# A change to a kernel

A Trainium2 kernel in Tile. Each change is traced through the code before it is run; then its result is given, and at the end why.

## The inputs

From the reference program:

~~~python
D_MODEL = 1024
BATCH = 1
SEQ = 2048
DEPTH = 1
DEC_BATCH = 8
DEC_SEQ = 1
PAST_LEN = 4096
PAGE_SIZE = 128
N_HEADS = 8
N_KV_HEADS = 2
HEAD_DIM = 64
ATTN_WIDTH = N_HEADS * HEAD_DIM
KV_WIDTH = N_KV_HEADS * HEAD_DIM
WINDOW = 128
BLOCK = 128
ROPE_THETA = 10000.0
ATTN_SCALE = HEAD_DIM ** -0.5
CONV_CH = D_MODEL - ATTN_WIDTH
CONV_K = 31
MIX_WIDTH = ATTN_WIDTH + CONV_CH
Q_END = ATTN_WIDTH
K_END = Q_END + KV_WIDTH
V_END = K_END + KV_WIDTH
IN_COLS = V_END + 2 * CONV_CH
D_FF = 2816
FFN_CONV_K = 3
PLE_DIM = 256
EPS = 1e-6
NEG_INF = -1e30
kernel_name = 'hymba_swa_sink_conformer_convffn_step'
_first_inputs = setup_inputs
_narrow_inputs = setup_inputs
~~~

The reference program's inputs, by name, type and shape:

~~~text
x_prompt: float32 [1, 2048, 1024]
x_sample: float32 [8, 1, 1024]
state_attn_k: float32 [1, 8, 128, 2, 64]
state_attn_v: float32 [1, 8, 128, 2, 64]
state_conv: float32 [1, 8, 30, 512]
state_ffn_conv: float32 [1, 8, 2, 2816]
p_prompt: float32 [1, 1, 2048, 256]
p_sample: float32 [1, 8, 1, 256]
norm_mix_g: float32 [1, 1024]
w_in: float32 [1, 1024, 1792]
q_norm_g: float32 [1, 64]
k_norm_g: float32 [1, 64]
attn_sinks: float32 [1, 8]
conv_w: float32 [1, 31, 512]
conv_b: float32 [1, 512]
conv_ln_g: float32 [1, 512]
conv_ln_b: float32 [1, 512]
w_out: float32 [1, 1024, 1024]
norm_ffn_g: float32 [1, 1024]
w_ffn_in: float32 [1, 1024, 5632]
ffn_conv_w: float32 [1, 3, 2816]
ffn_conv_b: float32 [1, 2816]
w_ffn_out: float32 [1, 2816, 1024]
norm_ple_g: float32 [1, 1024]
w_ple_gate: float32 [1, 1024, 1024]
w_ple_proj: float32 [1, 256, 1024]
~~~

## The kernel

This version passes the check below. Parts that the changes do not touch are left out, as marked.

~~~python
from contextlib import ExitStack
import concourse.bass as bass
import concourse.tile as tile
from concourse import mybir
from concourse._compat import with_exitstack
F32 = mybir.dt.float32
F32R = mybir.dt.float32r
BF16 = mybir.dt.bfloat16
AF = mybir.ActivationFunctionType
ALU = mybir.AluOpType
AX = mybir.AxisListType
PS = bass.MemoryType.PSUM
DR = bass.MemoryType.DRAM
DM = 1024
KD = 8
SEQ = 2048
NDEC = 8
HALF = 1024
QT = 512
# ... lines 20 to 23 left out
DFF = 2816
NF = DFF // 128
# ... lines 26 to 28 left out
def hybrid_layer_kernel(ctx: ExitStack, tc: tile.TileContext, I, O):
    nc = tc.nc
    DV, AC, GP, PE, SY = nc.vector, nc.scalar, nc.gpsimd, nc.tensor, nc.sync
# ... lines 32 to 39 left out
    def pool(name, bufs=1, side="left", space=None, reuse="tile"):
        kw = {"space": space} if space is not None else {"side": side}
# ... lines 42 to 44 left out
    const, _ = ctx.enter_context(tc.tile_pool(name="const", bufs=1, side="left")), None
    dram = ctx.enter_context(tc.tile_pool(name="dram", bufs=1, space=DR))
    mixd = [dram.tile([DM, HALF], F32, name="mixA"), dram.tile([DM, HALF + NDEC], F32, name="mixB")]
    glud = [dram.tile([CC, 30 + QT + (NDEC if q == 3 else 0)], F32, name=f"glud{q}") for q in range(4)]
    hd = [[dram.tile([128, HALF + NDEC], F32, name=f"h{i}_{m}") for m in range(KD)] for i in range(2)]
    actd = [dram.tile([128, HALF + NDEC], F32, name=f"actd{f}") for f in range(NF)]
    decd = dram.tile([NDEC, QKV], F32, name="decd")
    agd = [dram.tile([128, 2, 1024], F32, name=f"agd{i}") for i in range(8)]
    mixo = [dram.tile([2, CC, HALF], F32, name=f"mixo{i}") for i in range(2)]
# ... lines 54 to 56 left out
    def cload(name, shape, src):
        t = const.tile(shape, F32, name=name)
        SY.dma_start(t, src)
        return t
    w_pool, _ = ctx.enter_context(tc.tile_pool(name="wst", bufs=2, side="left")), None
    w4 = {}
    class W:
# ... lines 64 to 69 left out
        def add(src, keep=None, first=True):
            W.seq.append(("raw", src, keep) if first else ("hl", keep, None))
        @staticmethod
        def add_pair(g, u):
            W.seq.append(("raw", g, None))
            W.seq.append(("sum", u, None))
            W.seq.append(("a22", None, None))
        @staticmethod
        def load_to(n):
            while W.nload < min(n, len(W.seq)):
                kind, src, _ = W.seq[W.nload]
                if kind in ("raw", "sum"):
                    r = w_pool.tile([128, 1024], F32, tag="raw", bufs=2, name="raw")
                    dst = r.rearrange("p (k n) -> p k n", k=src.shape[1]) if len(src.shape) == 3 else r
                    SY.dma_start(dst, src)
# ... lines 85 to 90 left out
        def topup(ahead=3):
            late, W.stores = W.stores, []
            W.load_to(W.nuse + 2)
            while W.nsplit < min(W.nuse + ahead, len(W.seq)):
                i = W.nsplit
                kind, src, dst = W.seq[i]
                W.load_to(i + 1)
                if kind == "hl":
                    hl = W.whl()
                    SY.dma_start(hl.bitcast(F32), src)
                elif kind == "raw":
                    hl = W.whl()
                    r = W.raws.pop(i)
                    hilo(hl[:, 0], hl[:, 1], r)
                    if dst is not None:
                        W.stores.append((dst, hl))
                    if i + 1 < len(W.seq) and W.seq[i + 1][0] == "sum":
                        W.g = r
                elif kind == "sum":
                    g, u = W.g, W.raws.pop(i)
                    W.g, W.u = None, u
                    a11, a12, a21, a22 = g[:, :512], g[:, 512:], u[:, :512], u[:, 512:]
                    t = w4["pool"].tile([128, 512], F32, tag="s1f", bufs=1, name="s1f")
                    DV.tensor_tensor(t, a21, a22, op=ALU.add)
                    DV.tensor_tensor(a21, a11, a21, op=ALU.subtract)
                    DV.tensor_tensor(a11, t, a11, op=ALU.subtract)
                    DV.tensor_tensor(a12, a12, a11, op=ALU.subtract)
                    s24, s31 = W.whl(), W.whl()
                    hilo(s24[:, 0], s24[:, 1], g)
                    hilo(s31[:, 0, 512:], s31[:, 1, 512:], t)
                    hilo(s31[:, 0, :512], s31[:, 1, :512], a21)
                    hl = (s24, s31)
                else:
                    hl = w4["pool"].tile([128, 2, 512], F32R, tag="w4", bufs=1, name="w4")
                    hilo(hl[:, 0], hl[:, 1], W.u[:, 512:])
                    W.u = None
                W.hls[i] = hl
                W.nsplit += 1
                W.load_to(W.nsplit + 2)
            for dst, hl in late:
                SY.dma_start(dst, hl.bitcast(F32))
        @staticmethod
        def get(k=0):
            assert W.nuse + k in W.hls
            return W.hls[W.nuse + k]
        @staticmethod
        def done(n=1):
            for _ in range(n):
                W.hls.pop(W.nuse)
                W.nuse += 1
    def col(src, c0):
        return src[:, :, c0:c0 + 128]
# ... lines 143 to 146 left out
    for _ in range(2):
        for m in range(KD):
            W.add(col(w_out, m * 128))
    OUTP = [[(0, 512), (512, 512)], [(0, 384), (384, 384), (768, 264)]]
    for half in range(2):
        if half:
            for _ in range(2):
                for m in range(KD):
                    W.add(col(w_out, m * 128))
        for f in range(NF):
            W.add_pair(col(w_ffi, f * 128), col(w_ffi, DFF + f * 128))
        for _ in OUTP[half]:
            for mg in range(2):
                for f in range(0, NF, 2):
                    W.add(w_ffo[f * 128:(f + 2) * 128, mg * 512:(mg + 1) * 512].rearrange("(a p) n -> p a n", p=128))
    for _ in range(4):
        for m in range(KD):
            W.add(col(w_gate, m * 128))
    def mm3(ps, wh, wl, xh, xl, first, last, more=False):
        PE.matmul(ps, wh, xh, start=first, stop=False, skip_group_check=more)
        PE.matmul(ps, wh, xl, start=False, stop=False, skip_group_check=more)
        PE.matmul(ps, wl, xh, start=False, stop=last, skip_group_check=more)
    def mm_tile(ps, hl, R, o, n):
        for k in range(KD):
            mm3(ps, hl[:, 0, k * 128:(k + 1) * 128], hl[:, 1, k * 128:(k + 1) * 128],
                R[k][:, 0, o:o + n], R[k][:, 1, o:o + n], k == 0, k == KD - 1)
    def mm_prod(ps, hl, c0, R, o, n, first):
        for k in range(4):
            w = slice(c0 + k * 128, c0 + (k + 1) * 128)
            mm3(ps, hl[:, 0, w], hl[:, 1, w], R[k][:, 0, o:o + n], R[k][:, 1, o:o + n],
                first and k == 0, k == 3, more=not first)
# ... lines 178 to 183 stand in the diff
    ident = const.tile([128, 128], F32, name="ident")
    neghalf = const.tile([128, 16], F32, name="neghalf")
    GP.memset(neghalf, -0.5)
    ones = const.tile([128, 1], F32, name="ones")
    GP.memset(ones, 1.0)
    oinv = const.tile([128, 128], F32, name="oinv")
    GP.memset(oinv, 1.0 / CC)
    gains = const.tile([128, 3, KD], F32, name="gains")
    cvec = const.tile([128, 4, CK + 3], F32, name="cvec")
    t_p = ctx.enter_context(tc.tile_pool(name="tmp", bufs=2, side="left"))
    conv_p = ctx.enter_context(tc.tile_pool(name="conv", bufs=2, side="right"))
    at_p, at_st = pool("attn")
    for tg, n, bf in (("qn", 640, 1), ("t1", 640, 1), ("sq", 640, 1), ("kd", 256, 1), ("tab", 256, 1), ("vf", 128, 1),
                      ("sig", 520, 1), ("qT", 1024, 1), ("P", 1040, 2)):
        at_p.tile([128, n], F32R if tg == "qT" else F32, tag=tg, bufs=bf, name=f"first_{tg}")
# ... lines 199 to 207 left out
    def load_x(q):
        ts = []
        for t in range(4):
            xt = x_pool.tile([128, DM], F32, tag="x", name="x")
            SY.dma_start(xt, x_p[q * QT + t * 128:q * QT + (t + 1) * 128, :])
            ts.append(xt)
        xq[q] = ts
    def norm_x(q):
        ts = xq[q]
        ss = at_p.tile([128, 4], F32, tag="xs", name="xss")
# ... lines 218 to 236 left out
    def norm_xd():
# ... lines 238 to 241 left out
        ss = at_p.tile([64, 1], F32, tag="xs", name="xdss")
        jk = at_p.tile([64, 128], F32, tag="sq", bufs=1, name="xdj")
        AC.activation(jk, xd, func=AF.Square, accum_out=ss)
# ... lines 245 to 249 left out
        AC.activation(xd, xd, func=AF.Identity, scale=rs)
        T = ttile("xdT")
        PE.transpose(T[:, :64], xd, ident[:64, :64])
        AC.copy(xdT, T[:, :64])
    R1 = {}
    def xn_k(q, k):
        rt = r1_p.tile([128, 2, QT + NDEC], F32R, tag="r1", name="r1")
        g = gains[:, 0, k:k + 1]
# ... lines 258 to 260 left out
        AC.activation(rt[:, 0, :QT], T, func=AF.Identity, scale=g)
        DV.scalar_tensor_tensor(rt[:, 1, :QT], T, g, rt[:, 0, :QT].bitcast(F32), op0=ALU.mult, op1=ALU.subtract)
        if q == 3:
            xk = xdT.rearrange("p (b k) -> p b k", k=KD)[:, :, k]
            AC.activation(rt[:, 0, QT:], xk, func=AF.Identity, scale=g)
            DV.scalar_tensor_tensor(rt[:, 1, QT:], xk, g, rt[:, 0, QT:].bitcast(F32), op0=ALU.mult, op1=ALU.subtract)
        R1[q, k] = rt
# ... lines 268 to 280 left out
    AC.copy(gains.rearrange("p a k -> p (a k)"), T[:, :24])
    W.topup(1)
    for k in range(KD):
        xn_k(0, k)
    W.topup()
# ... lines 286 to 288 left out
    AC.copy(cvec.rearrange("p a k -> p (a k)"), T[:, :136])
# ... lines 290 to 302 left out
    def load_wq(n):
        for k in range(len(wq_raw), min(len(wq_raw) + n, KD)):
# ... lines 305 to 308 left out
    def split_wq():
        k = len(wq)
        if k < KD:
            r = wq_raw[k]
            t = wq_p.tile([128, 2, QKV], F32R, name=f"wq{k}")
            AC.copy(t[:, 0], r[:, :QKV])
            GP.tensor_tensor(t[:, 1], r[:, :QKV], t[:, 0].bitcast(F32), op=ALU.subtract)
            wq.append(t)
# ... lines 317 to 321 left out
    def conv_piece(conv_p, q):
        half, off = divmod(q * QT, HALF)
        co = []
        gi = {}
        def get(c):
            t = conv_p.tile([128, 30 + QT], F32, tag="gi", bufs=2, name="gi")
            if q == 0:
                GP.memset(t[:, 0:30], 0.0)
                SY.dma_start(t[:, 30:], glud[q][c * 128:(c + 1) * 128, 30:30 + QT])
            else:
                SY.dma_start(t, glud[q][c * 128:(c + 1) * 128, 0:30 + QT])
            gi[c] = t
        for c in range(4):
            while (q, c) not in glu_done:
                yield -1
            get(c)
            t = gi.pop(c)
            co.append(conv_p.tile([128, 520], F32, tag="co", bufs=5, name="co")[:, :QT])
            DV.tensor_scalar(co[c], t[:, 0:QT], cvec[:, c, 0:1], cvec[:, c, CK:CK + 1], op0=ALU.mult, op1=ALU.add)
            yield 350
            for i in range(1, CK):
                DV.scalar_tensor_tensor(co[c], t[:, i:i + QT], cvec[:, c, i:i + 1], co[c], op0=ALU.mult, op1=ALU.add)
                yield 610
        yield from layer_norm(conv_p, co, QT, 4, mixd[half], off)
    def layer_norm(conv_p, co, n, ntt, dst, off):
        s = t_p.tile([128, QT], F32, tag="s", bufs=2, name="lns")[:, :n]
        DV.tensor_tensor(s, co[0], co[1], op=ALU.add)
        DV.tensor_tensor(s, s, co[2], op=ALU.add)
        DV.tensor_tensor(s, s, co[3], op=ALU.add)
# ... lines 351 to 354 left out
        AC.copy(mean, T[:, :n])
        yield None
        sq = t_p.tile([128, QT], F32, tag="s", bufs=2, name="lnsq")[:, :n]
        for c in range(4):
            DV.tensor_tensor(co[c], co[c], mean, op=ALU.subtract)
# ... lines 360 to 362 left out
        AC.activation(sq, co[0], func=AF.Square)
        for c in range(1, 4):
            AC.activation(sq2, co[c], func=AF.Square)
            DV.tensor_tensor(sq, sq, sq2, op=ALU.add)
            yield None
        rs = conv_p.tile([128, 4], F32, tag="lnr", name="lnr")
# ... lines 369 to 379 left out
        rb = t_p.tile([128, QT], F32, tag="s", bufs=2, name="lnrb")[:, :n]
# ... lines 381 to 390 left out
    def conv_dec(conv_p, p):
        hist = p.tile([128, 2, CC], F32, tag="st", name="chist")
        src = I["state_conv"][0].rearrange("b t c -> (b t) c").rearrange("(r p) c -> p r c", p=120)
        SY.dma_start(hist[:120], src)
        cur = conv_p.tile([128, 4, 38], F32, tag="cur", bufs=1, name="cur")
        SY.dma_start(cur, glud[3].rearrange("(c p) t -> p c t", p=128)[:, :, 30 + QT - 30:])
        cod = conv_p.tile([128, 4, NDEC], F32, tag="co", bufs=5, name="cod")
        co = [cod[:, c] for c in range(4)]
        yield None
        for c in range(4):
            T = ttile("chT")
            for r in range(2):
                PE.transpose(T[:, r * 120:(r + 1) * 120], hist[:120, r, c * 128:(c + 1) * 128], ident[:120, :120])
            tm = t_p.tile([128, NDEC, 30], F32, tag="s", bufs=2, name="chm")
            DV.tensor_tensor(tm, T[:, :240].rearrange("p (b t) -> p b t", b=NDEC),
                             cvec[:, c, 0:30].unsqueeze(1).to_broadcast([128, NDEC, 30]), op=ALU.mult)
            DV.tensor_reduce(co[c], tm, axis=AX.X, op=ALU.add)
            DV.scalar_tensor_tensor(co[c], cur[:, c, 30:], cvec[:, c, 30:31], co[c], op0=ALU.mult, op1=ALU.add)
            DV.tensor_scalar_add(co[c], co[c], cvec[:, c, CK:CK + 1])
            yield None
        yield from layer_norm(conv_p, co, NDEC, 1, mixd[1], HALF)
        T = ttile("ncT")
        for c in range(4):
            PE.transpose(T[:38, c * 128:(c + 1) * 128], cur[:, c], ident)
        ncv = t_p.tile([38, CC], F32, tag="s", bufs=2, name="ncv")
        AC.copy(ncv, T[:38])
        SY.dma_start(O["new_conv_prompt"][0, 0], ncv[:30])
        SY.dma_start(O["new_conv_sample"][0, :, 29, :], ncv[30:38])
        yield None
    bg_list = []
    step_ns = [0]
    def bg(ns):
        p0 = tc.cur_priority
        while bg_list and ns > 0:
            try:
                c = next(bg_list[0])
            except StopIteration:
                bg_list.pop(0)
                continue
            if c == -1:
                break
            ns -= step_ns[0] if c is None else c
        tc.cur_priority = p0
    vts = {-1: v0}
    def qk_stage(b, pq, pkv):
# ... lines 436 to 446 left out
        for i in range(2):
            GP.tensor_tensor(tab[:r, i].rearrange("p a e d -> p (a e) d"),
                             cs[:r, i].unsqueeze(1).to_broadcast([r, 4, 32]),
                             gtab[:r, i].rearrange("p a e d -> p (a e) d"), op=ALU.mult)
        if b < 16:
            vt = at_p.tile([128, 2, 2, HD], F32R, tag="v", bufs=5, name="v")
            hilo(vt[:, :, 0], vt[:, :, 1], pkv[:, 128:256].rearrange("p (g d) -> p g d", g=2))
            vts[b] = vt
        if b >= 15:
            vf = at_p.tile([128, 128], F32, tag="vf", bufs=1, name="vf")
            AC.copy(vf[:r], pkv[:r, 128:256])
# ... lines 458 to 464 left out
        t1 = at_p.tile([128, 640], F32, tag="t1", bufs=1, name="t1")
# ... lines 466 to 470 left out
        if b == 16:
            DV.tensor_tensor(hv(qn[:r, :512], 8), hv(pq[:r], 8), rs[:r, 0:8].unsqueeze(2).to_broadcast([r, 8, HD]), op=ALU.mult)
            qsrc = qn
        DV.tensor_tensor(hv(qn[:r, 512:], 2), hv(pkv[:r, :128], 2), rs[:r, 8:10].unsqueeze(2).to_broadcast([r, 2, HD]), op=ALU.mult)
        for i, (a, e, h) in enumerate(((0, 512, 8), (512, 640, 2))):
            C = tab[:r, 0, i].rearrange("p e d -> p (e d)").unsqueeze(1).to_broadcast([r, h, HD])
            Sn = tab[:r, 1, i].unsqueeze(1).to_broadcast([r, h, 2, 32])
            src = (qsrc if i == 0 else qn)[:r, a:e]
            DV.tensor_tensor(hv(t1[:r, a:e], h), hv(src, h), C, op=ALU.mult)
            DV.tensor_tensor(sq[:r, a:e].rearrange("p (h e d) -> p h e d", h=h, e=2), sw(src, h), Sn, op=ALU.mult)
            if i == 0:
                GP.tensor_tensor(qn[:r, a:e], t1[:r, a:e], sq[:r, a:e], op=ALU.add)
            else:
                DV.tensor_tensor(kd[:r], hv(t1[:r, a:e], 2).unsqueeze(2).to_broadcast([r, 2, 2, HD]),
# ... lines 485 to 492 left out
    def attn_block(b, pq, pkv):
# ... lines 494 to 501 left out
        T2 = ttile("kTp")
        for g in range(2):
            PE.transpose(T2[:, g * 128:(g + 1) * 128], kd[:, g].rearrange("p a d -> p (a d)"), ident)
        hilo(qT[:, 0].rearrange("p j t -> p (j t)"), qT[:, 1].rearrange("p j t -> p (j t)"), T)
        s = b % 2 + 1
        k2 = T2[:, :256].rearrange("p (g t) -> p g t", g=2)
        hilo(kTr[:, 0, :, s, :], kTr[:, 1, :, s, :], k2)
# ... lines 509 to 513 left out
        def scores(g):
            P = at_p.tile([128, 4, 260], F32, tag="P", bufs=2, name="P")
            GP.tensor_copy(P[:, :, 256:257], sinkb[:, 4 * g:4 * g + 4].unsqueeze(2))
            Ps[g] = P
            S = [psS.tile([128, 2, 256], F32, tag="S", name="S") for _ in range(2)]
# ... lines 519 to 543 left out
        def p_tr(g):
            for c in cks:
# ... lines 546 to 549 left out
                hilo(PT[:, 0], PT[:, 1], T)
                PTs[g, c] = PT
        def pv(g):
# ... lines 553 to 562 left out
            AC.copy(ost.rearrange("p h t -> p (h t)"), Op)
            half, t0 = divmod(b * 128, HALF)
# ... lines 565 to 585 left out
    GROUPS = [[(0, 512)], [(0, 256), (256, 264)]]
    RW = 520
# ... lines 588 to 591 left out
    def st_tile(name):
        return P2["st"].tile([128, STW], F32, tag="st", name=name)
    def acc_tile(name):
        return acc_p.tile([128, HALF + NDEC], F32, tag="acc", bufs=1, name=name)
    def s2_tile(name):
        return t2_p.tile([128, RW], F32, tag="s2", bufs=3, name=name)
    def tt_of(o, n):
        out = []
        while n > 0:
            out.append((o // 128, o, min(128, n)))
# ... lines 602 to 605 left out
    def new_R(nm, where, dt=F32R):
        return [RP[w].tile([128, 2, RW], dt, tag=f"R{w}", bufs=(16, 12)[w - 1], name=nm) for w in where]
    def fill_mix(R, half, o, n, ks=range(KD), stage=None):
        stage = stage or s2_tile
        lo = o % 512
        for k in ks:
            s = stage("mst")
            rows = slice(k * 128, (k + 1) * 128)
            if k < 4:
                s2 = stage("mst2")
                npr = min(n, HALF - o)
                SY.dma_start(s[:, :npr], mixo[half][0, rows, o:o + npr])
                SY.dma_start(s2[:, :npr], mixo[half][1, rows, o:o + npr])
                if npr < n:
                    SY.dma_start(s[:, npr:n], mixd[half][rows, o + npr:o + n])
                (GP if half else DV).tensor_tensor(s[:, :npr], s[:, :npr], s2[:, :npr], op=ALU.add)
            else:
                SY.dma_start(s[:, :n], mixd[half][rows, o:o + n])
            hilo(R[k][:, 0, lo:lo + n], R[k][:, 1, lo:lo + n], s[:, :n])
    def stats(acc, rt, o, n, t0=None):
        T = ttile("st")
        tts = tt_of(o, n)
        for tt, to, r in tts:
            PE.matmul(T[:r, tt:tt + 1], acc[:, to:to + r], ones[:, 0:1], start=True, stop=True)
        for tt, to, r in tts:
            if r < 128:
                DV.tensor_copy(rt[:r, tt:tt + 1], T[:r, tt:tt + 1])
                rstd(rt[:r, tt:tt + 1], rt[:r, tt:tt + 1], rt[:r, tt:tt + 1], 1, DM)
        full = [tt for tt, to, r in tts if r == 128]
        a, e = full[0], full[-1] + 1
        DV.tensor_copy(rt[:, a:e], T[:, a:e])
        rstd(rt[:, a:e], rt[:, a:e], rt[:, a:e], e - a, DM)
    def bcast(rt, rb, o, n):
        T = ttile("rb")
        for tt, to, r in tt_of(o, n):
            PE.transpose(T[:, to - o:to - o + r], rt[:r, tt:tt + 1].to_broadcast([r, 128]), ident[:r, :r])
        AC.copy(rb[:, o:o + n], T[:, :n])
    def h_stage(half, k, o, n):
# ... lines 644 to 653 stand in the diff
        lo, hi = pieces[0][0], pieces[-1][0] + pieces[-1][1]
        t0 = half * HALF
        nt = (min(hi, HALF) - lo) // 128
        xr = xpool() if xpool else P2["st"].tile([128, STW], F32, tag="st", name="xr")
        xr = xr[:, :nt * 128].rearrange("p (a c) -> p a c", c=128)
        SY.dma_start(xr, x_p[t0 + lo:t0 + lo + nt * 128, m * 128:(m + 1) * 128].rearrange("(a p) c -> p a c", p=128))
        xsrc = [xr[:, a] for a in range(nt)]
        if xs is not None:
            xsrc.append(xs[:NDEC, m * 128:(m + 1) * 128])
        ho = P2["st"].tile([128, STW], F32, tag="st", name="hst")
        for o, n in pieces:
            ps = mtile("wo")
            mm_tile(ps[:, :n], hl, R, o - lo, n)
            T = ttile("xres")
            for tt, to, r in tt_of(o, n):
                src = xsrc[(to - lo) // 128]
                PE.transpose(T[:, to - o:to - o + r], src, ident[:r, :r])
            v = ho[:, o - lo:o - lo + n]
            AC.copy(v, T[:, :n])
            DV.tensor_tensor(v, v, ps[:, :n], op=ALU.add)
            add_sq(acc, v, m, o, n)
        SY.dma_start(hd[half][m][:, lo:hi], ho[:, :hi - lo])
        W.done()
        W.topup()
    def add_sq(acc, src, m, o, n):
        if m == 0:
            AC.activation(acc[:, o:o + n], src, func=AF.Square)
        else:
            sq = t_p.tile([128, QT], F32, tag="s", bufs=2, name="sqh")
            AC.activation(sq[:, :n], src, func=AF.Square)
            DV.tensor_tensor(acc[:, o:o + n], acc[:, o:o + n], sq[:, :n], op=ALU.add)
    def qkv_unit(q, t):
        b = q * 4 + t
        r = 128 if t < 4 else NDEC
        pq = psM.tile([128, 512], F32, tag="mm", name="pq")
        pk = psM.tile([128, 512], F32, tag="mm", name="pk")
        for k in range(KD):
            rt = R1[q, k]
            xh, xl = rt[:, 0, t * 128:t * 128 + r], rt[:, 1, t * 128:t * 128 + r]
            f, l = k == 0, k == KD - 1
# ... lines 694 to 701 left out
    def ag_unit(q, i):
        c, isa = divmod(i, 2)
        pieces = [(0, 512)] if q < 3 else [(0, 256), (256, 264)]
        N = QT + (NDEC if q == 3 else 0)
        hl = W.get()
        pss = []
        for o, n in pieces:
            ps = psM.tile([128, 512], F32, tag="mm", name="ag")
            for k in range(KD):
                mm3(ps[:, :n], hl[:, 0, k * 128:(k + 1) * 128], hl[:, 1, k * 128:(k + 1) * 128],
                    R1[q, k][:, 0, o:o + n], R1[q, k][:, 1, o:o + n], k == 0, k == KD - 1)
            pss.append(ps)
        W.done()
        if not isa:
            sig = at_p.tile([128, QT + NDEC], F32, tag="sig", bufs=1, name="sig")
            for (o, n), ps in zip(pieces, pss):
                AC.activation(sig[:, o:o + n], ps[:, :n], func=AF.Sigmoid)
            sigs[c] = sig
        else:
            sig = sigs.pop(c)
            gl = sig
            for (o, n), ps in zip(pieces, pss):
                DV.tensor_tensor(gl[:, o:o + n], ps[:, :n], sig[:, o:o + n], op=ALU.mult)
# ... lines 725 to 728 left out
        W.topup()
# ... lines 730 to 739 left out
    for q in range(4):
        ia = iq = 0
        L = len(orders[q])
        for si, ch in enumerate(orders[q]):
# ... lines 744 to 747 left out
            if ch == "a":
                ag_unit(q, ia)
                ia += 1
                if ia == 2 and q < 2:
                    bg_list.append(conv_piece(conv_p, q))
            else:
# ... lines 754 to 757 left out
                live.append(ent)
            run_live()
            bg(2500)
# ... lines 761 to 769 left out
            else:
                if si == L - 6:
                    x_st.close()
                    wq_st.close()
                    R_p = ctx.enter_context(tc.tile_pool(name="R", bufs=1, side="right", reuse_waits="tile"))
# ... lines 775 to 777 left out
                    def early_stage(name):
                        turn[0] += 1
                        return at_p.tile([128, 640], F32, tag=("t1", "sq", "qn")[turn[0] % 3], bufs=1, name=name)[:, :QT]
                if si >= L - 6 and 2 * (si - L + 6) < KD:
                    fill_mix(Rm0, 0, 0, 512, ks=range(2 * (si - L + 6), 2 * (si - L + 6) + 2), stage=early_stage)
            slot += 1
        if q < 3:
            for k in range(2, KD):
                xn_k(q + 1, k)
    r1_st.close()
    acc_p = ctx.enter_context(tc.tile_pool(name="acc", bufs=1, side="right", reuse_waits="tile"))
    acc = acc_tile("accA")
# ... lines 790 to 792 left out
    while live:
        w_out_unit(0, Rm0, mo, C0, acc)
        mo += 1
        run_live()
        bg(2500)
# ... lines 798 to 803 left out
    st_p = ctx.enter_context(tc.tile_pool(name="st", bufs=5, side="left", reuse_waits="tile"))
    const2 = ctx.enter_context(tc.tile_pool(name="const2", bufs=1, side="left", reuse_waits="tile"))
    fvec = const2.tile([128, NF, 20], F32, name="fvec")
    fhist = const2.tile([128, NF, 2], F32, name="fhist")
    fnew = const2.tile([128, NF, 10], F32, name="fnew")
    rts = [const2.tile([128, 9], F32, name=f"rt{i}") for i in range(4)]
    ps6 = ctx.enter_context(tc.tile_pool(name="ps6", bufs=6, space=PS, reuse_waits="tile"))
    P2["st"], P2["mm"] = st_p, ps6
    w4["pool"] = ctx.enter_context(tc.tile_pool(name="w4", bufs=1, side="left"))
    dec_p, dec_st = pool("dec")
    def decode_steps():
        for a in range(0, NF, 11):
# ... lines 816 to 824 left out
            AC.copy(fvec[:, a:a + 11].rearrange("p f j -> p (f j)"), T[:, :220])
# ... lines 826 to 831 left out
    def decode_attn():
        K = st_p.tile([128, NDEC, 128], F32, tag="st", name="dK")
        SY.dma_start(K, I["state_attn_k"][0].rearrange("b j g d -> j b (g d)"))
        q = dec_p.tile([NDEC, QKV], F32, name="dq")
# ... lines 836 to 838 left out
        kT = dec_p.tile([128, HALF + NDEC], F32, name="dkT")
        qTz = dec_p.tile([128, 64], F32, name="dqT")
        DV.memset(qTz, 0.0)
        qg = dec_p.tile([NDEC, 4, 2, HD], F32, name="dqg")
        DV.tensor_scalar_mul(qg, q[:, :512].rearrange("b (g h d) -> b h g d", g=2, h=4), -1.0)
        yield
        for a in range(2):
# ... lines 846 to 848 left out
            AC.copy(kT[:, a * 512:(a + 1) * 512], T)
        T = ttile("dqTp")
        for hh in range(4):
            PE.transpose(T[:, hh * 8:(hh + 1) * 8], qg[:, hh].rearrange("b g d -> b (g d)"), ident[:NDEC, :NDEC])
        PE.transpose(T[:, 32:40], q[:, 512:640], ident[:NDEC, :NDEC])
        for g in range(2):
            DV.tensor_copy(qTz[g * 64:(g + 1) * 64, g * 32:(g + 1) * 32], T[g * 64:(g + 1) * 64, :32])
        DV.tensor_copy(kT[:, HALF:], T[:, 32:40])
        dm = st_p.tile([128, HALF + NDEC], F32, tag="st", name="dmask")
        SY.dma_start(dm[:64], I["c_dmask"])
        P = dec_p.tile([64, HALF + NDEC], F32, name="dP")
# ... lines 860 to 870 left out
        AC.activation(P, P, func=AF.Exp, bias=mx[:, 3:4], accum_out=mx[:, 4:5])
# ... lines 872 to 875 left out
        Vc = st_p.tile([128, NDEC, 128], F32, tag="st", name="dV")
# ... lines 877 to 882 left out
        AC.copy(PT[:, :8].rearrange("p b r -> p (b r)"), T)
        T = ttile("dPTn")
        PE.transpose(T[:NDEC, :64], P[:, HALF:], ident[:64, :64])
        AC.copy(PT[:NDEC, 8], T[:NDEC, :64])
# ... lines 887 to 890 left out
        PE.matmul(T[:, :64], q[:, 640:768], PT[:NDEC, 8, :], start=False, stop=True)
        oc = dec_p.tile([128, 4, NDEC], F32, name="dOc")
        for g in range(2):
            AC.copy(oc[g * 64:(g + 1) * 64].rearrange("p h b -> p (h b)"), T[g * 64:(g + 1) * 64, g * 32:(g + 1) * 32])
            SY.dma_start(mixd[1][g * 256:(g + 1) * 256, HALF:].rearrange("(h d) b -> d h b", d=HD), oc[g * 64:(g + 1) * 64])
# ... lines 896 to 900 left out
    def dec_step():
        try:
            next(dec_gen)
        except StopIteration:
            pass
    def spread(m, first, n=KD):
        c = KD - first
        return range(n * (m - first) // c, n * (m - first + 1) // c) if m >= first else []
    step_ns[0] = 1300
    Rm1 = new_R("mixA1", [1] * 8)
    for m in range(mo, KD):
        w_out_unit(0, Rm0, m, C0, acc)
        if m == 4:
            while bg_list:
                bg(1e9)
        elif m < 4:
            bg(4000)
        fill_mix(Rm1, 0, 512, 512, ks=spread(m, mo))
        if m > 4:
# ... lines 920 to 925 stand in the diff
            if m == 0:
                stats(acc, rt, 0, 512)
# ... lines 928 to 947 stand in the diff
            SY.dma_start(b22[k], hd[half][k + 4][:, 512:512 + n])
            SY.dma_start(b12[k], hd[half][k][:, 512:512 + n])
        stats(acc, rt, 512, n)
        for o, c in C1[half]:
            bcast(rt, rb, o, c)
        if half:
            for k in range(KD):
                GP.memset(Rb[k][:, :, 512:n].bitcast(F32), 0.0)
        bc = rb[:, 512:512 + n]
        tt = DV.tensor_tensor
        def f32(t, p):
            return t[:, p, :n].bitcast(F32)
# ... lines 960 to 973 stand in the diff
            split(T3[k], b12[k])
        B22 = new_R("B22", wb)
        for k in range(4):
            split(B22[k], b22[k])
        T4 = new_R("T4", w4_)
        for k in range(4):
# ... lines 980 to 990 stand in the diff
            GP.tensor_copy(ext[:, 0:2], fhist[:, f, :])
        fv = fvec[:, f]
        w0, w1, w2, bi = (fv[:, i:i + 1] for i in (16, 17, 18, 19))
        def gate(o, n):
            t = s2_tile("ft")
            AC.activation(t[:, :n], ext[:, 2 + o:2 + o + n], func=AF.Identity, scale=w2, bias=bi)
            npr = min(n, HALF - o)
            DV.scalar_tensor_tensor(t[:, :npr], ext[:, 1 + o:1 + o + npr], w1, t[:, :npr], op0=ALU.mult, op1=ALU.add)
            DV.scalar_tensor_tensor(t[:, :npr], ext[:, o:o + npr], w0, t[:, :npr], op0=ALU.mult, op1=ALU.add)
            if npr < n:
                sv = fv[:, 0:16].rearrange("p (b s) -> p b s", s=2)
                DV.scalar_tensor_tensor(t[:, npr:n], sv[:, :, 1], w1, t[:, npr:n], op0=ALU.mult, op1=ALU.add)
                DV.scalar_tensor_tensor(t[:, npr:n], sv[:, :, 0], w0, t[:, npr:n], op0=ALU.mult, op1=ALU.add)
            AC.activation(t[:, :n], t[:, :n], func=AF.Gelu)
# ... lines 1005 to 1025 stand in the diff
            DV.tensor_tensor(ext[:, 514 + o:514 + o + n], Z[:, :n], s2, op=ALU.add)
            mm_prod(X[:, :n], h22, 0, T4, o, n, False)
            if o == last:
                W.topup(6)
            t = gate(o, n0)
# ... lines 1031 to 1045 stand in the diff
        def prep(n):
            while len(acts) < min(n, NF * len(pcs)):
# ... lines 1048 to 1056 stand in the diff
            for mg in range(2):
                ps = [mtile("fo") for _ in range(4)]
                for f in range(0, NF, 2):
                    hl = W.get()
                    for j in range(2):
                        a = acts[p * NF + f + j]
                        for i in range(4):
                            w = slice(j * 512 + i * 128, j * 512 + (i + 1) * 128)
                            mm3(ps[i][:, :n], hl[:, 0, w], hl[:, 1, w], a[:, 0, :n], a[:, 1, :n],
                                f + j == 0, f + j == NF - 1)
# ... lines 1067 to 1073 stand in the diff
                    m = 4 * mg + i
                    t = h_stage(half, m, o, n)
                    DV.tensor_tensor(t, t, ps[i][:, :n], op=ALU.add)
                    SY.dma_start(hd[half][m][:, o:o + n], t)
# ... lines 1078 to 1088 stand in the diff
        nst[0] += 1
        if nst[0] % 8 < 3:
            return s2_tile(name)
        return conv_p.tile([128, QT], F32, tag="co", bufs=5, name=name)
    Rmix = {}
    def mid_fill(p, mg, i):
        if (p, mg) != (1, 1):
            return
        if i == 0:
            while bg_list:
                bg(1e9)
            Rmix[0] = new_R("mixB0", [1] * 8)
        if i < KD:
            fill_mix(Rmix[0], 1, 0, 512, ks=[i], stage=mid_stage)
    ffn_out(0, acc2, [1] * 8 + [2] * 8 + [1] * 6 + [1] * 2 + [2] * 4 + [1] * 8 + [2] * 8, mid_fill,
            lambda p: stats(acc2, rts[1], *OUTP[0][p]))
    def co_tile():
        return conv_p.tile([128, QT], F32, tag="co", bufs=5, name="xrB")
    accB = acc_tile("accB")
    Rm1 = new_R("mixB1", [2] * 4 + [1] * 4)
    for o, n in C1[1]:
        fill_mix(Rm1, 1, o, n, stage=mid_stage)
    for m in range(KD):
        w_out_unit(1, Rmix[0], m, C0, accB, None, co_tile)
# ... lines 1113 to 1122 stand in the diff
        for o, n in (C1[half] if j else C0):
            for k in ks:
                hn_k(Rp[half, j], half, k, 2, rb, o, n)
    def ple_fill(p, mg, i):
        if (p, mg, i) == (2, 0, 0):
            rbs[0] = st_tile("rbA2")
            for o in (0, 512):
                bcast(rts[1], rbs[0], o, 512)
        if (p, mg) != (2, 1):
            return
        if i == 0:
            Rp[0, 0] = new_R("pA0", [2] * 2 + [1] * 4 + [2] * 2)
        if i < KD:
            ple_R(0, 0, [i], rbs[0])
    rbs = {}
    ffn_out(1, acc3, [1] * 4 + [2] * 8 + [1] * 4 + [2] * 4 + [1] * 2 + [1] * 6 + [1] * 4 + [2] * 8 + [1] * 4
# ... lines 1139 to 1141 left out
    def load_wp():
# ... lines 1143 to 1146 left out
        m = i % KD
        r = conv_p.tile([128, 2, 128], F32, tag="co", bufs=5, name="wpr")
        SY.dma_start(r, w_proj[:, m * 128:(m + 1) * 128].rearrange("(k p) c -> p k c", p=128))
        t = conv_p.tile([128, 2, 2, 128], F32R, tag="gi", bufs=2, name="wps")
        hilo(t[:, 0], t[:, 1], r)
# ... lines 1152 to 1155 left out
    def make_p(half, pcs, where):
        pt = new_R("pt", where)
        base = pcs[0][0]
        for o, n in pcs:
            pn = st_p.tile([128, STW], F32, tag="st", name="pn")[:, :1024].rearrange("p (a c) -> p a c", c=256)
            tts = tt_of(o, n)
            nt = sum(r == 128 for _, _, r in tts)
            SY.dma_start(pn[:, :nt], p_p[half * HALF + o:half * HALF + o + nt * 128, :].rearrange("(a p) c -> p a c", p=128))
            if nt < len(tts):
                SY.dma_start(pn[:NDEC, nt], p_s)
            for kp in range(2):
                T = ttile("pT")
                for i, (tt, to, r) in enumerate(tts):
                    PE.transpose(T[:, to - o:to - o + r], pn[:r, i, kp * 128:(kp + 1) * 128], ident[:r, :r])
                a = o - base
                hilo(pt[kp][:, 0, a:a + n], pt[kp][:, 1, a:a + n], T[:, :n])
# ... lines 1172 to 1175 left out
    def flush_y(keep):
        while len(pend) > keep:
# ... lines 1178 to 1180 left out
            for i, (tt, to, r) in enumerate(tts):
                PE.transpose(T[:r, i * 128:(i + 1) * 128], y[:, to - o:to - o + r], ident)
            ys = st_p.tile([128, STW], F32, tag="st", name="ys")[:, :512].rearrange("p (a c) -> p a c", c=128)
            nt = sum(r == 128 for _, _, r in tts)
            AC.copy(ys[:, :nt].rearrange("p a c -> p (a c)"), T[:, :nt * 128])
            t0 = half * HALF + o
            SY.dma_start(y_p[t0:t0 + nt * 128, m * 128:(m + 1) * 128].rearrange("(a p) c -> p a c", p=128), ys[:, :nt])
            if nt < len(tts):
                AC.copy(ys[:NDEC, nt], T[:NDEC, nt * 128:(nt + 1) * 128])
                SY.dma_start(y_s[:, m * 128:(m + 1) * 128], ys[:NDEC, nt])
    ple_n = [0]
    def ple_unit(half, R, m, pieces, pt):
        hl = W.get()
# ... lines 1194 to 1196 left out
        base = pieces[0][0]
        for o, n in pieces:
            a = o - base
            pg = mtile("pg")
            mm_tile(pg[:, :n], hl, R, a, n)
            pp = mtile("pp")
            for kp in range(2):
                mm3(pp[:, :n], wp[:, 0, kp], wp[:, 1, kp],
                    pt[kp][:, 0, a:a + n], pt[kp][:, 1, a:a + n], kp == 0, kp == 1)
            sg = s2_tile("sg")
            AC.activation(sg[:, :n], pg[:, :n], func=AF.Sigmoid)
            y = conv_p.tile([128, QT], F32, tag="co", bufs=5, name="y")
            DV.tensor_tensor(y[:, :n], sg[:, :n], pp[:, :n], op=ALU.mult)
            DV.tensor_tensor(y[:, :n], y[:, :n], h_stage(half, m, o, n), op=ALU.add)
            pend.append((half, m, o, n, y))
            flush_y(1)
        W.done()
        W.topup()
    pt0 = make_p(0, C0, [1] * 2)
    Rp[0, 1] = new_R("pA1", [2] * 2 + [1] * 6)
# ... lines 1217 to 1223 stand in the diff
    rbs[1] = st_tile("rb3")
    for o, n in C0 + C1[1]:
        bcast(rts[3], rbs[1], o, n)
    Rp[1, 0] = new_R("pB0", [1] * 4 + [2] * 4)
    for m in range(KD):
        ple_unit(0, Rp[0, 1], m, C1[0], pt1)
        ple_R(0, 1, [m], rbs[1])
        if m == 4:
            pb0 = make_p(1, C0, [1] * 2)
    Rp[1, 1] = new_R("pB1", [2] * 4 + [1] * 4)
    for m in range(KD):
        ple_unit(1, Rp[1, 0], m, C0, pb0)
        ple_R(1, 1, [m], rbs[1])
        if m == 4:
            pb1 = make_p(1, C1[1], [2] * 2)
    for a in range(0, NF, 4):
        nf = min(4, NF - a)
        T = ttile("nfT")
        for i in range(nf):
            PE.transpose(T[:10, i * 128:(i + 1) * 128], fnew[:, a + i, :], ident)
        s = t2_p.tile([10, RW], F32, tag="s2", bufs=3, name="nfs")
        AC.copy(s[:, :nf * 128], T[:10, :nf * 128])
        SY.dma_start(O["new_ffn_conv_prompt"][0, 0, :, a * 128:(a + nf) * 128], s[0:2, :nf * 128])
        SY.dma_start(O["new_ffn_conv_sample"][0, :, 1, a * 128:(a + nf) * 128], s[2:10, :nf * 128])
    for m in range(KD):
# ... lines 1249 to 1275 left out
def kernel(**inputs):
# ... lines 1277 to 1292 left out
    return tuple(r.results[0][f"out_{n}"] for n, _ in _OUTS)
~~~

## The check

Each version is built for the chip and then run in the instruction-level simulator with its race detector on. The run must end, and the outputs must be finite and agree with the reference within bounds. A version can fail by a data race, a semaphore race, a deadlock, NaN or inf, wrong values, a read of memory that it has not written, or a refusal by the build. The simulator fills memory that was never written with NaN and refuses most reads of bytes that still belong to an earlier tile. Tile gives a tile its slot at its first write; tiles of one tag take their slots in the order in which the code first writes them, while other ready work may be reordered; a deadlock over slots is found when the kernel is built.

## Change 1, to the kernel above

~~~diff
--- before.py
+++ after.py
@@ -178,6 +178,9 @@
     def hilo(hi, lo, src):
         AC.copy(hi, src)
         DV.tensor_tensor(lo, src, hi.bitcast(F32), op=ALU.subtract)
+    def hl_inplace(t, n):
+        v = t[:, 1, :n].bitcast(F32)
+        hilo(t[:, 0, :n], t[:, 1, :n], v)
     def rstd(dst, ss, tmp, cols, n):
         GP.tensor_scalar(tmp, ss, 1.0 / n, EPS, op0=ALU.mult, op1=ALU.add)
         GP.tensor_tensor(dst, tmp, neghalf[:dst.shape[0], :cols], op=ALU.pow)
@@ -644,10 +647,11 @@
         t = s2_tile("hs")
         SY.dma_start(t[:, :n], hd[half][k][:, o:o + n])
         return t[:, :n]
-    def hn_k(R, half, k, gi, rb, o, n):
-        t = h_stage(half, k, o, n)
+    def hn_k(R, half, k, gi, rb, o, n, keep=None):
+        src = h_stage(half, k, o, n)
+        t = src if keep is None else keep
         lo = o % 512
-        DV.scalar_tensor_tensor(t, t, gains[:, gi, k:k + 1], rb[:, o:o + n], op0=ALU.mult, op1=ALU.mult)
+        DV.scalar_tensor_tensor(t, src, gains[:, gi, k:k + 1], rb[:, o:o + n], op0=ALU.mult, op1=ALU.mult)
         hilo(R[k][:, 0, lo:lo + n], R[k][:, 1, lo:lo + n], t)
     def w_out_unit(half, R, m, pieces, acc, xs=None, xpool=None):
         hl = W.get()
@@ -920,6 +924,7 @@
             dec_step()
     def w_out_second(half, R, acc, rt, Rb, step, xs=None, xpool=None):
         rb = st_tile("rb")
+        b11 = []
         for m in range(KD):
             w_out_unit(half, R, m, C1[half], acc, xs, xpool)
             step()
@@ -928,20 +933,24 @@
             if m == 1:
                 bcast(rt, rb, 0, 512)
             for k in spread(m, 2):
-                hn_k(Rb, half, k, 1, rb, 0, 512)
-        return rb
+                if k < 4:
+                    b11.append(conv_p.tile([128, RW], F32, tag="co", bufs=5, name="b11"))
+                    if half:
+                        GP.memset(b11[k][:, 512:], 0.0)
+                hn_k(Rb, half, k, 1, rb, 0, 512, b11[k][:, :512] if k < 4 else None)
+        return rb, b11
     Rb = new_R("bA", [1] * 8)
-    rb = w_out_second(0, Rm1, acc, rts[0], Rb, dec_step)
+    rb, b11 = w_out_second(0, Rm1, acc, rts[0], Rb, dec_step)
     for _ in range(20):
         dec_step()
     dec_st.close()
     RP[2] = ctx.enter_context(tc.tile_pool(name="R2", bufs=1, side="right", reuse_waits="tile"))
-    def build_T(half, Rb, rb, acc, rt, w2, w1, wt, w3, wb, w4_):
+    def build_T(half, Rb, rb, b11, acc, rt, w2, w1, wt, w3, wb, w4_):
         n = 512 + (NDEC if half else 0)
         T2, T1 = new_R("T2", w2), new_R("T1", w1)
         tmp = [t.bitcast(F32) for t in new_R("tB", wt, F32)]
         b22, b12 = [t[:, 0, :n] for t in tmp], [t[:, 1, :n] for t in tmp]
-        t1 = [conv_p.tile([128, RW], F32, tag="co", bufs=5, name="t1f")[:, :n] for _ in range(4)]
+        t1 = [t[:, :n] for t in b11]
         t2 = [conv_p.tile([128, RW], F32, tag="gi", bufs=2, name="t2f")[:, :n] for _ in range(2)]
         t2 += [conv_p.tile([128, RW], F32, tag="co", bufs=5, name="t2f")[:, :n], s2_tile("t2f")[:, :n]]
         for k in range(4):
@@ -960,14 +969,13 @@
         def split(t, src):
             hilo(t[:, 0, :n], t[:, 1, :n], src)
         for k in range(4):
+            DV.scalar_tensor_tensor(b12[k], b12[k], gains[:, 1, k:k + 1], bc, op0=ALU.mult, op1=ALU.mult)
+            tt(t1[k], b12[k], t1[k], op=ALU.subtract)
+            split(T1[k], t1[k])
+        for k in range(4):
             DV.scalar_tensor_tensor(b22[k], b22[k], gains[:, 1, k + 4:k + 5], bc, op0=ALU.mult, op1=ALU.mult)
-            DV.scalar_tensor_tensor(b12[k], b12[k], gains[:, 1, k:k + 1], bc, op0=ALU.mult, op1=ALU.mult)
-            tt(t1[k], b12[k], f32(Rb[k], 0), op=ALU.subtract)
-            tt(t1[k], t1[k], f32(Rb[k], 1), op=ALU.subtract)
             tt(t2[k], b22[k], t1[k], op=ALU.subtract)
             split(T2[k], t2[k])
-        for k in range(4):
-            split(T1[k], t1[k])
         T3 = new_R("T3", w3)
         for k in range(4):
             tt(b12[k], b22[k], b12[k], op=ALU.subtract)
@@ -980,11 +988,14 @@
             tt(t2[k], f32(Rb[k + 4], 0), t2[k], op=ALU.subtract)
             tt(t2[k], t2[k], f32(Rb[k + 4], 1), op=ALU.add)
             split(T4[k], t2[k])
-        return Rb[:4], Rb[4:], T2, T1, T3, B22, T4
-    def ffn_in(half, RT, f):
-        B11, B21, T2, T1, T3, B22, T4 = RT
-        hg, (hs, ht), h22 = W.get(0), W.get(1), W.get(2)
-        ext, sa, sb = st_tile("ext"), st_tile("snA"), st_tile("snB")
+        return T2, T1, T3, B22, T4
+    class FfnIn:
+        pass
+    def ffn_in(half, Rb, f, base=0):
+        B11, B21 = Rb[:4], Rb[4:]
+        hg = W.get(base)
+        ext, sa = st_tile("ext"), st_tile("snA")
+        sbs = []
         if half == 0:
             GP.memset(ext[:, 0:2], 0.0)
         else:
@@ -1005,21 +1016,29 @@
             return t
         tot = sum(n for _, n in GROUPS[half])
         last = GROUPS[half][-1][0]
-        for o, n in GROUPS[half]:
+        def first(o, n):
             n0 = min(n, 512 - o)
-            s1, s2 = sa[:, o:o + n], sa[:, RW + o:RW + o + n]
-            s5, s3 = sb[:, o:o + n], sb[:, RW + o:RW + o + n]
+            s1 = sa[:, o:o + n]
             X = mtile("X")
             mm_prod(X[:, :n], hg, 0, B11, o, n, True)
             AC.copy(s1, X[:, :n])
             Y = mtile("Y")
             mm_prod(Y[:, :n], hg, 512, B21, o, n, True)
             DV.tensor_tensor(ext[:, 2 + o:2 + o + n0], Y[:, :n0], s1[:, :n0], op=ALU.add)
-            mm_prod(X[:, :n], hs, 0, T2, o, n, False)
-            AC.copy(s2, X[:, :n])
+            return X
+        def second(o, n, X, RT):
+            T2, T1, T3, B22, T4 = RT
+            (hs, ht), h22 = W.get(1), W.get(2)
+            if not sbs:
+                sbs.append(st_tile("snB"))
+            sb = sbs[0]
+            n0 = min(n, 512 - o)
+            s2, s5, s3 = sa[:, RW + o:RW + o + n], sb[:, o:o + n], sb[:, RW + o:RW + o + n]
             Z = mtile("Z")
             mm_prod(Z[:, :n], ht, 512, T1, o, n, True)
             AC.copy(s5, Z[:, :n])
+            mm_prod(X[:, :n], hs, 0, T2, o, n, False)
+            AC.copy(s2, X[:, :n])
             mm_prod(X[:, :n], ht, 0, T3, o, n, False)
             AC.copy(s3, X[:, :n])
             mm_prod(Z[:, :n], hs, 512, B22, o, n, False)
@@ -1031,15 +1050,39 @@
             DV.tensor_tensor(t[:, :n0], t[:, :n0], X[:, :n0], op=ALU.mult)
             SY.dma_start(actd[f][:, o:o + n0], t[:, :n0])
             GP.tensor_tensor(s3, s3, s5, op=ALU.add)
-        t = gate(512, tot)
-        DV.tensor_tensor(t[:, :tot], t[:, :tot], sb[:, RW:RW + tot], op=ALU.mult)
-        SY.dma_start(actd[f][:, 512:512 + tot], t[:, :tot])
-        if half == 0:
-            GP.tensor_copy(fhist[:, f, :], ext[:, HALF:HALF + 2])
-        else:
-            GP.tensor_copy(fnew[:, f, :], ext[:, HALF:HALF + 10])
-        W.done(3)
-        bg(5500)
+        def finish(ns):
+            sb = sbs[0]
+            t = gate(512, tot)
+            DV.tensor_tensor(t[:, :tot], t[:, :tot], sb[:, RW:RW + tot], op=ALU.mult)
+            SY.dma_start(actd[f][:, 512:512 + tot], t[:, :tot])
+            if half == 0:
+                GP.tensor_copy(fhist[:, f, :], ext[:, HALF:HALF + 2])
+            else:
+                GP.tensor_copy(fnew[:, f, :], ext[:, HALF:HALF + 10])
+            W.done(3)
+            bg(ns)
+        u = FfnIn()
+        u.first, u.second, u.finish = first, second, finish
+        return u
+    def ffn_in_all(half, Rb, build, ns, start=None):
+        gs = GROUPS[half]
+        u0 = ffn_in(half, Rb, 0)
+        x0 = [u0.first(*g) for g in gs]
+        W.topup(4)
+        u1 = ffn_in(half, Rb, 1, 3)
+        x1 = [u1.first(*g) for g in gs]
+        RT = build()
+        if start:
+            start()
+        for u, xs in ((u0, x0), (u1, x1)):
+            for g, X in zip(gs, xs):
+                u.second(*g, X, RT)
+            u.finish(ns)
+        for f in range(2, NF):
+            u = ffn_in(half, Rb, f)
+            for g in gs:
+                u.second(*g, u.first(*g), RT)
+            u.finish(ns)
     def ffn_out(half, acc, where, step=None, done=None):
         pcs = OUTP[half]
         acts = []
@@ -1048,9 +1091,8 @@
                 p, f = divmod(len(acts), NF)
                 o, c = pcs[p]
                 a, = new_R("act", [where[len(acts)]])
-                t = s2_tile("as")
-                SY.dma_start(t[:, :c], actd[f][:, o:o + c])
-                hilo(a[:, 0, :c], a[:, 1, :c], t[:, :c])
+                SY.dma_start(a[:, 1, :c].bitcast(F32), actd[f][:, o:o + c])
+                hl_inplace(a, c)
                 acts.append(a)
         prep(6)
         for p, (o, n) in enumerate(pcs):
@@ -1067,7 +1109,7 @@
                     W.done()
                     W.topup()
                     prep((p + 1) * NF + f + 2 if mg else p * NF + min(NF, f + 8))
-                    bg(3000)
+                    bg(3700)
                     if step:
                         step(p, mg, f // 2)
                 for i in range(4):
@@ -1078,11 +1120,11 @@
                     add_sq(acc, t, m, o, n)
             if done:
                 done(p)
-    RT = build_T(0, Rb, rb, acc, rts[0], [2] * 4, [2] * 4, [2] * 4, [1] * 4, [1] * 4, [2] * 4)
-    step_ns[0] = 2500
-    bg_list += [conv_piece(conv_p, 2), conv_piece(conv_p, 3), conv_dec(conv_p, st_p)]
-    for f in range(NF):
-        ffn_in(0, RT, f)
+    def start_conv():
+        step_ns[0] = 2500
+        bg_list.extend([conv_piece(conv_p, 2), conv_piece(conv_p, 3), conv_dec(conv_p, st_p)])
+    ffn_in_all(0, Rb, lambda: build_T(0, Rb, rb, b11, acc, rts[0], [2] * 4, [2] * 4, [2] * 4, [1] * 4, [1] * 4, [2] * 4),
+               4300, start_conv)
     acc2 = acc_tile("acc2")
     nst = [0]
     def mid_stage(name):
@@ -1113,10 +1155,8 @@
     xs = st_tile("xs")
     SY.dma_start(xs[:NDEC, :DM], x_s)
     Rb = new_R("bB", [1] * 4 + [2] * 4)
-    rb = w_out_second(1, Rm1, accB, rts[2], Rb, lambda: None, xs, co_tile)
-    RT = build_T(1, Rb, rb, accB, rts[2], [2] * 4, [1] * 4, [1] * 4, [2] * 4, [1] * 4, [1] * 4)
-    for f in range(NF):
-        ffn_in(1, RT, f)
+    rb, b11 = w_out_second(1, Rm1, accB, rts[2], Rb, lambda: None, xs)
+    ffn_in_all(1, Rb, lambda: build_T(1, Rb, rb, b11, accB, rts[2], [2] * 4, [1] * 4, [1] * 4, [2] * 4, [1] * 4, [1] * 4), 0)
     acc3 = acc_tile("acc3")
     Rp = {}
     def ple_R(j, half, ks, rb):
@@ -1217,7 +1257,7 @@
     for m in range(KD):
         ple_unit(0, Rp[0, 0], m, C0, pt0)
         ple_R(1, 0, [m], rbs[0])
-        if m == 0:
+        if m == 3:
             stats(acc3, rts[3], 0, HALF + NDEC)
         if m == 4:
             pt1 = make_p(0, C1[0], [2] * 2)
~~~

### Trace

1. Hunks in order.
- `hl_inplace`: new helper that splits `t[:, 1]` into `t[:, 0]` and `t[:, 1]`.
- `hn_k`: gains `keep`, a separate fp32 destination for the normalised value.
- `w_out_second`: allocates four `b11` tiles (tag "co", bufs 5), memsets their columns 512.. when `half`, and returns them.
- `build_T`: `t1` becomes views of `b11`, the T1/T2 order changes, and Rb is no longer returned.
- `ffn_in`: split into `first`, `second`, `finish`, with "snB" allocated later and Z's T1 product placed before X's T2 product.
- `ffn_in_all`: runs `first` for f=0 and f=1, then `build()`, then the seconds. Adds `W.topup(4)` and `ffn_in(half, Rb, 1, 3)`.
- `ffn_out`: DMA goes straight into `a[:, 1]`; bg budget 3700.
- Call sites: `start_conv`; half 1 drops `co_tile` in `w_out_second`.
- PLE: `stats(acc3, ...)` moves from m==0 to m==3.

2. `hl_inplace`. The DMA writes `a[:, 1, :c]` as F32, `AC.copy` reads it and writes `a[:, 0, :c]`, then the Vector subtract reads both and overwrites `a[:, 1]` at the same elements. Input and output coincide exactly, and a two-tensor op has no 2-port mode by the Trainium skill's Vector page, so no half runs ahead of its own read. Operands are legal SBUF. Tile orders DMA, ACT and DVE by these accesses. The matmuls read only `:n`, with c equal to n. This closes.

3. Does `co` overflow its 5 slots? `b11` takes 4, first written at k=0..3 through `hn_k` or the memset. `build_T` takes one more "co" for `t2`: 4+1=5. In half 0, `while bg_list: bg(1e9)` at m==4 emptied the earlier conv pieces, if mo is at most 4, and the next ones are appended by `start_conv` after `build()`. In half 1 the `xr` tiles of `w_out_second` moved from "co" to "st". The `mid_stage` users of "co" come earlier in code and end with `fill_mix`. Closes on the printed lines; whether the hidden part of the decode generator uses "co" is not printed.

4. `st` has bufs=5. In half 1, `w_out_second` has `xs`, `rb`, `xr`, `hst`: at most 4 needed at a time. Afterwards come `ext0`, `snA0`, `ext1`, `snA1`, with `rb` still needed: 5. "snB" is requested only in `second`, after `build_T`, where `bc = rb[...]` has its last reader. None of rb's readers depends on snB, so the slot comes free. For u1, `snB1` needs a slot from u0's tiles, whose accessors are all emitted by u0's `finish`. No cycle.

5. PSUM "mm" tiles in ps6, 6 buffers. Half 0: `GROUPS[0]` has one group, so X0 and X1 are held plus a Y or Z: 3. Half 1: two groups, so 4 X tiles are held across `build()`, plus Y or Z: 5. Below 6. Each X group has its own tile, and the later products use `start=False`, so they accumulate on the bits that `first` set, as intended.

6. Weights. On entry nuse=0 (relative) and items 0,1,2 are split. `W.topup(4)` splits item 3 ("raw" of f=1), and `W.get(3)` finds it. `W.g = r` is kept, and `load_to(6)` loads item 4's raw: two raw tiles, bufs 2. Item 3's hl is written after item 0's last reader (`first` of u0) is emitted. `topup(6)` in u0's `second` splits items 4 and 5 after the h22 products. After `done(3)`, u1 uses `get(1)`=item 4 and `get(2)`=item 5. `topup(6)` in u1's `second` gives items 6,7,8. For f=2 base is 0 with item 6 present. Indices agree. The buffer count of `W.whl` is not printed, but the order needs no more than three.

7. T algebra. Old `t1 = b12 - Rb.hi - Rb.lo`; new `t1 = b12 - b11`, with b11 the fp32 value behind hi and lo. For k in 0..3, T1 is computed before T2 = b22 - t1. b12 is scaled in the first loop and used in T3 later. Same values.

8. Who writes columns 512..519 of Rb in half 1 before `first` reads them? `new_R("bB", ...)` only allocates. `hn_k(Rb, half, k, 1, rb, 0, 512, ...)` has lo=0, n=512, so it writes `R[k][:, 0:2, 0:512]`. The new memset is `GP.memset(b11[k][:, 512:], 0.0)`, which touches b11, not Rb. The only line that writes Rb past 512 is in `build_T`: `GP.memset(Rb[k][:, :, 512:n].bitcast(F32), 0.0)` with n=520.

9. Order in `ffn_in_all(1, ...)`: `x0 = [u0.first(*g) for g in gs]` precedes `RT = build()`. With `GROUPS[1] = [(0, 256), (256, 264)]`:
- First trip, (0, 256): reads Rb columns 0..255, all written.
- Second trip, (256, 264): `mm_prod(X[:, :n], hg, 0, B11, o, n, True)` reads `R[k][:, 0, 256:520]` and `R[k][:, 1, 256:520]` for k=0..3. Columns 512..519 have no write under this tile yet. Y does the same on B21, i.e. Rb[4..7].
- u1 repeats both. For f=2 onward the memset has run.

Could the scheduler hoist the memset ahead? It follows the matmuls in code and overlaps their reads, so Tile records write-after-read and keeps it behind them. In the previous version `build_T` ran wholly before `ffn_in`, which made the read legal.

10. What do those bytes hold? Tags R1 and R2 recycle slots used by half 0's T, act and mix tiles, so the eight columns of both planes belong to earlier tiles or were never written. Half 0 is untouched: its group is (0, 512).

11. Remaining places. `stats(acc3)` at m==3 still precedes `bcast(rts[3], ...)`, which stands after that loop, and `acc3` is complete. `hn_k` with keep=None is unchanged.

12. Weighing. Slots, banks and weight order close, so a refusal or deadlock at build is not expected. The half 1 `first` calls read Rb[k][:, :, 512:520] ahead of their only write on every schedule. The forecast is that the simulator refuses this read of bytes not yet owned by the tile, before NaN or wrong values are examined.

Verdict before the run: it reads memory that it has not written, or goes out of bounds (chance of passing: 4 in 100).

### Result

The version read memory that it had not written, or went out of bounds.

~~~text
RuntimeError: Attempt to read data for sbuf tensor bB_12190 (id: 1289) accessed memory that's potentially conflicting with
  - wq5_425 (line 316, id: 68)
~~~

## Trying a fix

Step 9 found it. `bB_12190` (id 1289) is half 1's `Rb`; the refused bytes still counted as `wq5_425` (id 68, its `wq_p.tile` at line 316), an older owner than step 10 guessed. The zeroing of columns 512..519 must precede `first`.

~~~diff
--- before.py
+++ after.py
@@ -938,4 +938,6 @@
                     if half:
                         GP.memset(b11[k][:, 512:], 0.0)
+                if half:
+                    GP.memset(Rb[k][:, :, 512:].bitcast(F32), 0.0)
                 hn_k(Rb, half, k, 1, rb, 0, 512, b11[k][:, :512] if k < 4 else None)
         return rb, b11
@@ -960,7 +962,4 @@
         for o, c in C1[half]:
             bcast(rt, rb, o, c)
-        if half:
-            for k in range(KD):
-                GP.memset(Rb[k][:, :, 512:n].bitcast(F32), 0.0)
         bc = rb[:, 512:512 + n]
         tt = DV.tensor_tensor
~~~

`spread(m, 2)` reaches every k from 0 to 7 once, so all eight `Rb` tiles get both planes of columns 512..519 zeroed before `first` reads them. `RW` is 520, the old upper bound. The memset becomes each tile's first write, in the same order as before, and no tile is added: 12 mix tiles plus 4 fill the 16 slots of R1. What remains is a value error or race in half 1 or later that the early stop hid. Chance of passing: 88 in 100.

The patched version passed the check.

The run confirms that zeroing columns 512..519 in the `hn_k` loop of `w_out_second` is enough for the whole check, later parts of half 1 included; the patched version was not run on a chip. The patch cures the fault: the same memset stands earlier, no wait serves the check alone, and the early `first` calls of `u0` and `u1` stay. It gives up no part of the change. The other padding memset, on `b11`, already stood in that loop, and no other printed place needs mending.

## Why change 1 failed

The deciding rule comes from the check: most reads of a tile, a matmul's among them, need an earlier write of those bytes under that tile. Before the change, `build_T` stood wholly before every `ffn_in` of its half in the code, which put the padding write ahead of its readers.

A chip would meet the fault too (not run). Stale bytes would enter X columns 256..263 of the second group, pass through `s2` and `s3`, and could spoil the decode columns for f=0 and f=1.

The trace in hindsight. Steps 8 and 9 decide the case, and both hold. Step 10's "belong to earlier tiles" holds; the half 0 tiles that it names wrote at most columns 0..511, so the refused bytes still counted as an earlier weight tile's.

Step 6 has a false detail. Item 4's raw was already loaded by `W.load_to(W.nsplit + 2)`, that is `load_to(5)`, when item 2 was split; `load_to(6)` adds only item 5, an "a22" entry that takes no "raw" tile. The two raw tiles still fit. Step 7's "Same values" is true only up to rounding: the old form rounded two subtractions, the new one rounds one.

The columns 256..519, n=520, the five "st" tiles and the five live PSUM tiles recount correctly. Step 6 rested on the unprinted buffer count of `W.whl`, and step 3 on the unprinted decode generator and on the value of `mo`, which the printed lines do not give. The patched version keeps these orders, so its pass settles those doubts, and the slot and weight order of steps 4 to 6, for the checker. It settles nothing about the chip.

To carry over. When consumers are moved ahead of a build step, list every write inside that step, padding memsets included, and compare all the bytes that the consumers read with those that the remaining earlier writers cover, for each group width.
